# A change to a kernel

A Trainium2 kernel in raw Bass. Each change is traced through the code before it is run; then its result is given, and at the end why.

## The inputs

From the reference program:

~~~python
D_MODEL = 1024
BATCH = 1
SEQ = 256
DEPTH = 2
N_HEADS = 8
HEAD_DIM = 64
ATTN_WIDTH = N_HEADS * HEAD_DIM
ROT_DIM = HEAD_DIM // 4
ROPE_THETA = 500000.0
MOBA_BLOCK = 256
MOBA_TOPK = 3
Q_CHUNK = 32
CONV_WIDTH = D_MODEL // 2
CONV_KERNEL = 31
D_FF = 4 * D_MODEL
IN_COLS = 3 * ATTN_WIDTH + 2 * CONV_WIDTH + 2 * D_MODEL
DN_ALPHA = (2 * DEPTH) ** 0.25
DN_BETA = (8 * DEPTH) ** -0.25
ADA_SCALE = 0.1
LN_EPS = 1e-5
NEG_INF = -1e30
BLOCK = 128
A_HEADS = 8
A_PATTERNS = ((128, 1), (512, 4), (2048, 16))
A_WIDTH = A_HEADS * HEAD_DIM
B_HEADS = 4
B_QK_DIM = HEAD_DIM
B_V_DIM = 2 * HEAD_DIM
B_WIDTH = B_HEADS * B_V_DIM
C_HEADS = 8
C_Q_RANK = 768
C_KV_RANK = 256
C_NOPE = 64
C_ROPE = 32
C_V = 64
C_WIDTH = C_HEADS * C_V
ROPE_THETA_2 = 10000.0
REL_BUCKETS = 32
REL_MAX_DIST = 2048
IN_SIZES = (A_WIDTH, A_WIDTH, A_WIDTH,
            2 * B_HEADS * B_QK_DIM, 2 * B_HEADS * B_QK_DIM, B_WIDTH,
            C_Q_RANK, C_KV_RANK, C_ROPE)
N_BRANCH = 3
EPS = 1e-6
def setup_inputs(seed=0):
    out = dict(first_inputs(seed))
    for name, value in second_inputs(seed + 1).items():
        if name != "x":
            out[name + "_2"] = value
    return out
def setup_inputs(seed=0):
    import zlib
    import numpy as np
    out = dict(_drawn_inputs(seed))
    spreads = {}
    factors = {'conv_dw_b': 3.523,
     'conv_ln_g': 8.0,
     'conv_ln_b': 8.0,
     'lambda_q2_2': 3.32,
     'mla_q_norm_g_2': 8.0,
     'mla_kv_norm_g_2': 3.379}
    for name, (base, spread) in spreads.items():
        noise = np.random.default_rng([zlib.crc32(name.encode()), seed]).standard_normal(out[name].shape)
        drawn = base * np.exp(spread * noise) if base else spread * noise
        out[name] = __import__('jax').numpy.asarray(drawn.astype(out[name].dtype))
    for name, factor in factors.items():
        out[name] = (out[name] * factor).astype(out[name].dtype)
    return out
~~~

## The kernel

This version passes the check below. Parts that the changes do not touch are left out, as marked.

~~~python
from contextlib import ExitStack
import concourse.bass as bass
import numpy as np
from concourse import mybir
F32 = mybir.dt.float32
F32R = mybir.dt.float32r
I32 = mybir.dt.int32
ALU = mybir.AluOpType
ACT = mybir.ActivationFunctionType
AX = mybir.AxisListType.X
P = 128
SEQ = 256
TOKS = SEQ // P
D = 1024
DC = D // P
LAYERS = 2
NT = 512
KG = 2
RING = 4
HEADS, HD = 8, 64
AW = HEADS * HD
# ... lines 22 to 26 left out
RH = ROT // 2
# ... lines 28 to 33 left out
TRI = 3 * P
IN2 = 4128
IN2_W, IN2_T = 344, 12
QR, KVR = 768, 256
NOPE, ROPE, CV = 64, 32, 64
QH = NOPE + ROPE
FF2 = 2816
HT = 256
# ... lines 42 to 55 left out
    def count(self, extra=0, times=1):
        value = (self.k + extra) * times
        for r, step in self.regs:
            value = r * (step * times) + value
        return value
# ... lines 61 to 64 left out
class Weights:
    def __init__(self, nc, ctx, tag, dmas, before=None, groups=0, tiles=0):
        sb = lambda n, dt: ctx.enter_context(nc.sbuf_tensor(n, [P, RING, KG * NT], dt))
        sem = lambda n: ctx.enter_context(nc.semaphore(n))
# ... lines 69 to 85 left out
        for place, src in parts:
            sp.dma_start(place(self.raw[:, s, :]), src).then_inc(self.raw_in[s], 16)
    def split_hi(self, act, pos, cols=KG * NT):
# ... lines 89 to 92 left out
    def split_lo(self, dve, pos, cols=KG * NT):
# ... lines 94 to 97 left out
    def part(self, pe, pos, lhs, k0, width, chunks, tok, out, first, last, tile_end=True):
        s = pos.slot(RING)
        lhs_hi, lhs_lo = lhs
        if tok == 0:
            pe.wait_ge(self.lo_done, pos.count(RING + 1 + self.groups))
        for c in range(chunks):
            a_hi = lhs_hi[:, k0 + c, tok * P:(tok + 1) * P]
            a_lo = lhs_lo[:, k0 + c, tok * P:(tok + 1) * P]
            w_hi = self.hi[:, s, c * width:(c + 1) * width]
            w_lo = self.lo[:, s, c * width:(c + 1) * width]
            pe.matmul(out, a_hi, w_hi, start=first and c == 0, stop=False)
            pe.matmul(out, a_hi, w_lo, start=False, stop=False)
            mm = pe.matmul(out, a_lo, w_hi, start=False, stop=last and c == chunks - 1)
        if last and tile_end and tok == 0:
            mm.then_inc(self.tile0_done, 1)
        if tok == TOKS - 1:
            mm.then_inc(self.used, 1)
        return mm
# ... lines 116 to 137 left out
    def multiply(self, pe, pos, lhs, k0, width, chunks, outs, first, last, tile_end=True,
                 vacant=None, between=None):
        for tok, out in enumerate(outs):
# ... lines 141 to 149 left out
        for tok, out in enumerate(outs):
# ... lines 151 to 160 left out
    def columns(self, pe, pos, rhs, k0, outs, first, last, vacant=None):
# ... lines 162 to 186 left out
    def wait_used(self, eng, group):
        eng.wait_ge(self.used, group.count(RING + 1 + self.groups))
class Turns:
    def __init__(self, nc, ctx, ident, before=None, turns=0, splits=0):
        sem = lambda n: ctx.enter_context(nc.semaphore(n))
# ... lines 192 to 217 left out
    def take(self, act, pos, out, rows=P, cols=NT, scale=1.0, view=None):
# ... lines 219 to 222 left out
    def take_hi(self, act, pos, out, cols=NT, scale=1.0, view=None):
# ... lines 224 to 227 left out
    def take_lo(self, dve, pos, split, out, hi, cols=NT, scale=1.0, view=None):
# ... lines 229 to 233 left out
class Heads:
    def __init__(self, nc, ctx, sems, tag, score_banks, turn_banks, mask=None):
        sb = lambda n, s: ctx.enter_context(nc.sbuf_tensor(f"{n}_{tag}", s, F32))
        sem = lambda n: sems.enter_context(nc.semaphore(f"{n}_{tag}"))
# ... lines 238 to 247 left out
        self.S, self.T = score_banks, turn_banks
# ... lines 249 to 340 left out
T_IN, T_FF = IN1 // NT, FF1 // NT
# ... lines 342 to 344 left out
PAIRS = HEADS // 2
G_IN, G_SQ, G_HALF = T_IN * 4, 8, 4
G1 = G_IN + 2 * G_HALF + G_SQ + T_FF * 8
# ... lines 348 to 368 left out
def first_block(nc, sems, dr, x_res, W, T, prod, acc, prod_free, mix_g, mix_in, hide, ones, small, load_constants, consts_in,
                bias_rows):
    ctx = ExitStack()
    with ctx:
        sb = lambda n, s, dt=F32: ctx.enter_context(nc.sbuf_tensor(n, s, dt))
        sem = lambda n: sems.enter_context(nc.semaphore(n))
# ... lines 375 to 377 left out
        uT = (sb("uT_hi", [P, DC, SEQ], F32R), sb("uT_lo", [P, DC, SEQ], F32R))
        aT = (sb("aT_hi", [P, 4, SEQ], F32R), sb("aT_lo", [P, 4, SEQ], F32R))
        cT = tuple(part[:, 4:8, :] for part in uT)
        proj = sb("proj", [P, TOKS, IN1])
# ... lines 382 to 384 left out
        r_rows, h_rows = proj[:, :, 2 * D + NT:3 * D], proj[:, :, 3 * D:3 * D + NT]
        ada_raw = sb("ada_raw", [P, 4, D])
        ada_acc = proj[:, 0, 0:D]
# ... lines 388 to 391 left out
        ada_first = sb("ada_first", [P, 2, D])
        ada_rest = sb("ada_rest", [P, 4, D])
# ... lines 394 to 408 left out
        trig = sb("trig", [P, 2, TOKS, RH])
# ... lines 410 to 418 left out
        gate2_in, gate2_used = [sem(f"gate2_in{slot}") for slot in range(2)], sem("gate2_used")
        passed = sem("passed")
        ada_summed, ada_taken = sem("ada_summed"), sem("ada_taken")
# ... lines 422 to 426 left out
        vec_in, u_ready, u2_ready = sem("vec_in"), sem("u_ready"), sem("u2_ready")
# ... lines 428 to 432 left out
        squared, hidden_hi, hidden_lo = sem("squared"), sem("hidden_hi"), sem("hidden_lo")
        ln_stats, ln_rstd, x_normed, x_ready = sem("ln_stats"), sem("ln_rstd"), sem("x_normed"), sem("x_ready")
        FIRST = [(v, k) for k in range(6) for v in (1, 0)] + [(1, 6), (1, 7), (0, 6), (0, 7)]
        HALVES = 2 + PAIRS
        SUMS, FILLS, BIASES = HALVES + 3, 4 * HALVES + 2 * DC, HALVES + 1
        def layer(r, const, per):
            return Pos(const, (r, per))
        def half_tile(l, f, b):
            return layer(l, 2 * (f - 1) + b, 2 * (T_FF - 1))
        def in_pair(l, t, const, per, step):
            return Pos(const + step * t, (l, per)) if isinstance(t, int) else Pos(const, (l, per), (t, step))
        def sync(sp):
# ... lines 445 to 465 left out
            for l in range(LAYERS):
                ls = slice(l, l + 1)
                w_in, w_up, w_down = dr["w_in"][ls], dr["w_up"][ls], dr["w_down"][ls]
                def in_tile(t, pos):
                    for g in range(4):
                        weights(pos + g, w_in, g * KG * P, bass.ds(t * NT, NT) if not isinstance(t, int)
                                else slice(t * NT, (t + 1) * NT))
# ... lines 473 to 516 left out
                def gate2_rows(k):
                    n = layer(l, k, T_FF)
                    sp.wait_ge(gate2_used, n.count(1))
                    sp.dma_start(gate2_raw[n.slot(2)], ada_chunks(l, k, 1, slice(5 * D, 6 * D)).rearrange("p a n -> p (a n)")).then_inc(gate2_in[n.slot(2)], 16)
# ... lines 521 to 525 left out
                if l < LAYERS - 1:
                    sp.wait_ge(first_zero, l + 1)
                    for v in range(2):
                        sp.dma_start(ada_first[0:1, v, :], dr["b_ada"][l + 1:l + 2, v * D:(v + 1) * D]).then_inc(next_b_in, 16)
                else:
                    sp.dma_start(mix_g[:, :], dr["ln_mix_g_2"][0:1, :].to_broadcast([P, D])).then_inc(mix_in, 16)
                ada_bias(layer(l, HALVES, SUMS), l, slice(5 * D, 6 * D), ada_b[0:1, :])
                if l < LAYERS - 1:
# ... lines 534 to 545 stand in the diff
                pool.wait_ge(ready, n)
                pool.tensor_tensor(var_eps[:, tok:tok + 1], mv[:, tok, 1:2], eps, ALU.add)
                pool.drain()
                pool.tensor_tensor(rstd[:, tok:tok + 1], var_eps[:, tok:tok + 1], half_neg, ALU.pow).then_inc(done, 1)
            bias_rows.send(pool)
            for l in range(LAYERS):
                pool.wait_ge(x_ready, layer(l, 0, TOKS).count(1))
                settle(pool, passed)
                ls = slice(l, l + 1)
                pool.dma_start(conv_rows[0:CONV_K, :], dr["conv_dw_w"][ls].rearrange("a k c -> (a k) c")).then_inc(vec_in, 16)
                pool.dma_start(conv_rows[CONV_K:CONV_K + 1, :], dr["conv_dw_b"][ls, :]).then_inc(vec_in, 16)
                for n, name in enumerate(("conv_ln_g", "conv_ln_b")):
                    pool.dma_start(cln_vec[:, n, :], dr[name][ls, :].to_broadcast([P, CW])).then_inc(vec_in, 16)
# ... lines 559 to 562 left out
                for n, name in enumerate(("ln_mix_g", "ln_mix_b")):
                    pool.dma_start(ln_vec[:, n, :], dr[name][ls, :].to_broadcast([P, D])).then_inc(vec_in, 16)
                for m in range(2):
                    if m == 1:
                        pool.wait_ge(x_normed, layer(l, 0, 1).count(1))
                        settle(pool, passed)
                        for n, name in enumerate(("ln_ffn_g", "ln_ffn_b")):
                            pool.dma_start(ln_vec[:, n, :], dr[name][ls, :].to_broadcast([P, D])).then_inc(vec_in, 16)
                    for tok in range(TOKS):
                        norm_rstd(layer(l, 2 * m + tok, 2 * TOKS).count(1), ln_stats, ln_rstd, tok)
        def scalar(act):
            def split(pos, n=4):
                for g in range(n):
                    W.split_hi(act, pos + g)
            def take_tile(tile, last_group, outs, func=ACT.Copy, scale=1.0, done=None):
                for tok, out in enumerate(outs):
                    W.wait_tile(act, tok, tile, last_group)
                    act.activation(out, prod[tok][:, :], func, scale=scale).then_inc(prod_free[tok], 1)
            def hpad_take(c, l):
                T.take(act, layer(l, F_GLU[c], F_ALL), hpad[:, c % 2, CONV_K - 1:], cols=SEQ, scale=0.5)
            def ada_take(n, out, banks):
                act.wait_ge(ada_summed, n.count(3))
                for h, bank in enumerate(banks):
                    a = act.copy(out[:, h * NT:(h + 1) * NT], bank[:, :])
                a.then_inc(ada_taken, 1)
# ... lines 588 to 598 left out
            for l in range(LAYERS):
# ... lines 600 to 656 left out
                def pair(t):
                    last = isinstance(t, int)
# ... lines 659 to 700 left out
                for n in range(4):
                    T.take_hi(act, layer(l, F_U2 + n, F_ALL),
# ... lines 703 to 708 stand in the diff
                        if f > 1:
                            act.wait_ge(squared, half_tile(l, f - 1, tok).count(1))
                            act.wait_ge(hidden_hi, half_tile(l, f - 1, tok).count(1))
# ... lines 712 to 717 stand in the diff
                        split(before + 5, 2)
                        sums(0)
# ... lines 720 to 726 stand in the diff
                    else:
                        W.wait_used(act, before + 3)
                        for b in range(2):
                            act.wait_ge(prod_free[b], tile.count(2))
                            act.activation(aT[0][:, 2 * b:2 * b + 2, :].rearrange("p c t -> p (c t)"), r_rows[:, b, :], ACT.Square)\
                               .then_inc(hidden_hi, 1)
                hidden(0, layer(l, N_TILES - T_FF, N_TILES), layer(l, at + 3, G1), layer(l, F_H, F_ALL), layer(l, at + 4, G1), 0)
                for f in range(1, T_FF):
# ... lines 735 to 742 stand in the diff
                    W.split_lo(dve, pos + g)
            def first_chunk(i, k, cols=slice(0, D)):
# ... lines 745 to 803 left out
            for l in range(LAYERS):
                first = lambda v: ada_first[:, v, :]
                dve.wait_ge(consts_in, 48)
                def take_u_lo(n):
                    place = lambda p: p[:, 4 * (n % 2):4 * (n % 2) + 4, n // 2 * P:(n // 2 + 1) * P]
# ... lines 809 to 970 left out
                for j in range(2):
# ... lines 972 to 982 left out
                    if j == 0:
                        for n in range(2):
                            place = lambda p: p[:, :, n * P:(n + 1) * P]
# ... lines 986 to 988 left out
                for j in range(2):
# ... lines 990 to 1008 left out
                    for tok in range(TOKS):
                        place = lambda p: p[:, 4 * j:4 * j + 4, tok * P:(tok + 1) * P]
# ... lines 1011 to 1034 left out
                def take_u2_lo(n):
                    place = lambda p: p[:, 4 * (n % 2):4 * (n % 2) + 4, n // 2 * P:(n // 2 + 1) * P]
# ... lines 1037 to 1054 left out
                def gate2_chunk(f):
                    n = layer(l, f, T_FF)
                    dve.wait_ge(gate2_in[n.slot(2)], n.over(2).count(1, 16))
                    if f == 0:
                        dve.wait_ge(ada_b_in, layer(l, HALVES, BIASES).count(1, 16))
                    dve.scalar_tensor_tensor(ada_acc, gate2_raw[n.slot(2)], c_act[:, f:f + 1], ada_acc if f > 0 else ada_b[:, :],
                                             ALU.mult, ALU.add).then_inc(gate2_used, 1)
                def next_chunk(k):
                    for v in range(2):
                        n = layer(l, 4 * HALVES + 2 * k + v, FILLS)
# ... lines 1065 to 1067 left out
                        dve.scalar_tensor_tensor(ada_first[:, v, :], ada_raw[:, n.slot(4), :], c_act[:, k:k + 1], ada_first[:, v, :],
                                                 ALU.mult, ALU.add).then_inc(ada_used[v], 1)
                    if k == DC - 1:
# ... lines 1071 to 1076 stand in the diff
                            dve.wait_ge(hidden_lo, half_tile(l, f - 1, tok).count(1))
                        dve.wait_ge(prod_free[tok], tile.count(2))
# ... lines 1079 to 1094 stand in the diff
                            place = lambda p: p[:, :, tok * P:(tok + 1) * P]
# ... lines 1096 to 1107 stand in the diff
                x_itself(0)
                split(layer(l, at + 6, G1), 2)
                hidden(layer(l, N_TILES - T_FF, N_TILES), layer(l, F_H, F_ALL), layer(l, S_H, S_ALL))
                dve.drain()
                for f in range(1, T_FF):
                    for g in range(0, 4, 2):
                        split(Pos(at + g, (l, G1), (f, 8)), 2)
                        if f == 1 and l < LAYERS - 1:
                            next_chunk(g // 2)
                    hidden(Pos(N_TILES - T_FF, (l, N_TILES), (f, 1)), None, None, f, Pos(at + 4, (l, G1), (f, 8)))
# ... lines 1118 to 1124 stand in the diff
                    dve.drain()
                    dve.tensor_tensor(shift1, shift1, u_rows[:, 1, :], ALU.add)
                    dve.drain()
                else:
                    dve.wait_ge(mix_in, 16)
# ... lines 1130 to 1136 stand in the diff
                    else:
                        W.wait_used(dve, layer(l, G1 - 3 + 2 * j, G1))
                    residual(j, tok, acc[2 * j + tok][:, :], 3)
            def first_h(tok, h):
                cols = slice(h * NT, (h + 1) * NT)
                if h == 0:
                    dve.wait_ge(ln_rstd, layer(LAYERS - 1, TOKS + tok, 2 * TOKS).count(1))
                normed(u_rows[:, tok, cols], x_res[:, tok, cols], tok, ada_first[:, 1, cols], ada_first[:, 0, cols]).then_inc(u_ready, 1)
# ... lines 1145 to 1148 left out
        def tensor(pe):
            def vacated(tile_n):
                return lambda tok: pe.wait_ge(prod_free[tok], tile_n.count(1))
# ... lines 1152 to 1155 left out
            def sum_rows(banks, rows, last=False):
                for h, bank in enumerate(banks):
                    mm = pe.matmul(bank[:, :], ones[:, :], rows[:, h * NT:(h + 1) * NT], start=True, stop=last)
                if last:
                    mm.then_inc(ada_summed, 1)
# ... lines 1161 to 1167 left out
            for i, (v, k) in enumerate(FIRST):
# ... lines 1169 to 1173 left out
                for h in range(2):
                    mm = pe.matmul(acc[2 + h][:, :], c_wide[:, k, :], first_raw[i][:, h * NT:(h + 1) * NT],
                                   start=k == 0, stop=k == DC - 1)
                mm.then_inc(first_used, 1)
                if k < 4:
                    if k == 0:
                        pe.wait_ge(first_b_in, 16)
                    bank, at = ((2, D), (3, D + NT), (0, 0), (1, NT))[k]
# ... lines 1182 to 1185 left out
            for l in range(LAYERS):
# ... lines 1187 to 1201 left out
                def mod_rows(m):
                    for i in range(4):
                        pe.wait_ge(ada_in[i], layer(l, 4 * m + i, FILLS).over(4).count(1, 16))
                        for k in range(2 * i, 2 * i + 2):
                            c = k % 4 * 32
                            mm = pe.matmul(acc[0][c:c + 32, :], c_wide[:, k, 0:32], ada_raw[:, i, k % 2 * NT:(k % 2 + 1) * NT],
# ... lines 1208 to 1241 left out
                def pair(t):
                    last = isinstance(t, int)
# ... lines 1244 to 1307 left out
                for tok in range(TOKS):
                    for i, (j, g) in enumerate(OUT_ORDER[4:8]):
                        W.part(pe, layer(l, at + 4 + i, G1), uT, KG * g, NT, KG, tok, (outs, late)[j][tok], False, g == 3)
# ... lines 1311 to 1314 left out
                def hidden_turn():
                    for tok in range(TOKS):
                        pe.wait_ge(h_ready, layer(l, tok, TOKS).count(1))
# ... lines 1318 to 1324 stand in the diff
                    if first:
                        for tok in range(TOKS):
# ... lines 1327 to 1332 stand in the diff
                                vacated(layer(l + 1, 0, N_TILES))(tok)
                            next_rows(1)
                        for g in range(2):
                            W.multiply(pe, pos + (2 * j + g), aT, KG * g, NT, KG,
# ... lines 1337 to 1344 left out
                def step(f):
                    up, nt = layer(l, at + 4 + 8 * f, G1), layer(l, N_TILES - T_FF + 1 + f, N_TILES)
# ... lines 1347 to 1350 left out
                    W.columns(pe, up + 2, uT, 4, outs, False, False)
                    W.columns(pe, up + 3, uT, 6, outs, False, True)
# ... lines 1353 to 1368 stand in the diff
            def first_h(n):
                pe.wait_ge(u_ready, 4 * LAYERS + n + 1)
# ... lines 1371 to 1374 left out
QA, KA, VA, QB, KB, VB, CQ = (n * AW for n in range(7))
CKV = CQ + QR
KR = CKV + KVR
UQ_W, UKV = QR // 2, CV * 2 * HEADS
LAT_TILES = 4
# ... lines 1380 to 1388 left out
G2 = G2_FF + HTILES * 6
# ... lines 1390 to 1402 left out
S2_M = S2_B + BH
S2_U2 = S2_M + 4
# ... lines 1405 to 1411 stand in the diff
    return Pos(F2_A + 2 * n if b <= 2 else F2_B + (3 * b - 2 if b < BH + 2 else 2 * b + BH), (l, F2))
def out_turn(l, b):
    return Pos(F2_B + 6 + 3 * b, (l, F2))
class BiasRows:
    def __init__(self, nc, ctx, dr, scratch):
        sem = lambda n: ctx.enter_context(nc.semaphore(n))
        self.dr, self.scratch = dr, scratch
        self.tables_in, self.summed, self.copied, self.in_dram = (
# ... lines 1420 to 1424 left out
    def load(self, sp):
        for place, src in ((self.buckets, self.dr["bias_rows"]), (self.table[0:BUCKETS, :], self.dr["rel_bias_table_2"]),
                           (self.table[BUCKETS:BUCKETS + 2, :], self.dr["bias_kinds"])):
            sp.dma_start(place, src).then_inc(self.tables_in, 16)
    def multiply(self, pe, bank):
        pe.wait_ge(self.tables_in, 48)
        pe.matmul(bank[0:AH + BH, 0:REL], self.table, self.buckets, start=True, stop=True).then_inc(self.summed, 1)
    def copy(self, act, bank):
        act.wait_ge(self.summed, 1)
        act.copy(self.rows, bank[0:AH + BH, 0:REL]).then_inc(self.copied, 1)
    def send(self, pool):
        pool.wait_ge(self.copied, 1)
        pool.dma_start(self.scratch, self.rows).then_inc(self.in_dram, 16)
def second_block(nc, sems, dr, out, scratch, bias_rows, x_res, W, T, prod, acc, prod_free, mix_g, mix_in, x_sq, x_squares, x_rstd,
                 hide, small):
    ctx = ExitStack()
    with ctx:
        sb = lambda n, s, dt=F32: ctx.enter_context(nc.sbuf_tensor(n, s, dt))
        sem = lambda n: sems.enter_context(nc.semaphore(n))
        ident = T.ident
        H = Heads(nc, ctx, sems, "b", acc[0:2], acc[2:4])
        uT = (sb("hT_hi", [P, DC, SEQ], F32R), sb("hT_lo", [P, DC, SEQ], F32R))
        aT = (sb("yaT_hi", [P, 4, SEQ], F32R), sb("yaT_lo", [P, 4, SEQ], F32R))
        bT = (sb("ybT_hi", [P, 4, SEQ], F32R), sb("ybT_lo", [P, 4, SEQ], F32R))
        cT = tuple(part[:, 4:8, :] for part in uT)
        proj = sb("proj_b", [P, TOKS, IN2])
        h_rows, y_rows, u2_rows = (proj[:, :, 0:D] for _ in range(3))
# ... lines 1452 to 1458 left out
        lat_g = sb("lat_g", [P, QR + KVR])
        sub_g = sb("sub_g", [P, 2 * HD])
        lam_vec, lam_prod = sb("lam_vec", [P, 4, HD]), sb("lam_prod", [P, 2, HD])
        lam_const = sb("lam_const", [P, 2])
        lam_sum, lam_exp = sb("lam_sum", [P, 2]), sb("lam_exp", [P, 2])
        lam_neg = sb("lam_neg", [P, 1])
        trig = sb("trig_b", [P, TOKS, ROPE])
        rope_tmp = [proj[:, 0, n * HT:(n + 1) * HT].rearrange("p (t h e) -> p t h e", t=TOKS, h=HEADS)
                    for n in range(4)]
        rope_tmp_k = [gates[:, 1, n * ROPE:(n + 1) * ROPE].rearrange("p (t e) -> p t e", t=TOKS) for n in range(4)]
        yb_rows = sb("yb_rows", [P, TOKS, 2 * HD])
        lat_squares, lat_rstd = sb("lat_squares", [P, 4]), sb("lat_rstd", [P, 4])
        sub_sq = sb("sub_sq", [P, TOKS * P])
# ... lines 1472 to 1479 stand in the diff
        lam_ready, lam_exped = sem("lam_ready"), sem("lam_exped")
        h_ready, lat_ready, u2_ready = sem("h_ready_b"), sem("lat_ready"), sem("u2_ready_b")
# ... lines 1482 to 1486 left out
        first_banks = [prod, acc[0:2], acc[2:4], prod]
# ... lines 1488 to 1491 left out
        def layer(r, const, per):
            return Pos(const, (r, per))
# ... lines 1494 to 1497 left out
        def take_bias(copy, eng, b):
            eng.wait_ge(bias_turned, b + 1)
            rows = acc[b % 4][:, :].rearrange("p (h k) -> p h k", h=2)
            copy(bias[:, 2 * b:2 * b + 2, P:TRI], rows)
            return copy(bias[:, 2 * b:2 * b + 2, 0:P], rows[:, :, P:SEQ]).then_inc(bias_out, 1)
        def taken_tiles(eng, tok, tile_n, extra):
            eng.wait_ge(prod_free[tok], tile_n.count(extra + TILES1))
        def sync(sp):
            def rows(pos, src, row, col, width):
                part = lambda c: ((lambda place: place[:, c * width:(c + 1) * width]),
                                  src[:, bass.ds(row + c * P, P), col].rearrange("a p n -> (a p) n"))
                W.load(sp, pos, part(0), part(1))
            for l in range(LAYERS):
# ... lines 1511 to 1519 stand in the diff
                    sp.dma_start(mix_g[:, :], row("ln_mix_g", D)).then_inc(mix_in, 16)
# ... lines 1521 to 1543 stand in the diff
                    for g in range(3):
                        rows(layer(l, G2_UQ + 3 * t + g, G2), ws["w_uq"], g * KG * P, bass.ds(t * UQ_W, UQ_W), UQ_W)
                for t in range(2):
                    for c in range(2):
                        part = lambda h: ((lambda place: place[:, h * HT:(h + 1) * HT]),
# ... lines 1549 to 1561 left out
                def gate_up(k, pos):
                    for g in range(4):
                        part = lambda h, name: (
# ... lines 1565 to 1578 left out
            sp.wait_ge(vec_free, LAYERS)
# ... lines 1580 to 1617 left out
        def scalar(act):
            def split(pos, n, cols=KG * NT):
                for g in range(n):
                    W.split_hi(act, pos + g, cols)
# ... lines 1622 to 1642 left out
            for l in range(LAYERS):
# ... lines 1644 to 1679 left out
                else:
                    for t in range(LAT_TILES):
                        if t > 0:
                            split(layer(l, 4 + 4 * t, G2), 3, KG * IN2_W)
                        take_scaled(layer(l, t, N2), layer(l, 3 + 4 * t, G2), in_cols(t + (IN2_T - LAT_TILES)), IN2_W, first_banks[t])
                        if t > 0:
                            split(layer(l, 7 + 4 * t, G2), 1, KG * IN2_W)
                def in_step(t, at, tile):
                    split(at, 3, KG * IN2_W)
# ... lines 1689 to 1697 stand in the diff
                for tok in range(TOKS):
                    sq = mean_squares(proj[:, tok, CKV:CKV + KVR], KVR, 2 + tok)
                sq.then_inc(lat_sq_done, 1)
                for t in range(1, IN2_T - LAT_TILES - 1):
# ... lines 1702 to 1707 stand in the diff
                    split(layer(l, G2_UQ + 2 * tok, G2), 2 - tok, KG * UQ_W)
                take_scaled(layer(l, IN2_T - 1, N2), layer(l, G2_UQ - 1, G2), in_cols(IN2_T - LAT_TILES - 1), IN2_W)
# ... lines 1710 to 1827 left out
        def vector(dve, last_residual, first_h, last_x):
            def split(pos, n, cols=KG * NT):
                for g in range(n):
                    W.split_lo(dve, pos + g, cols)
            def rms(out, rows, scale, g):
                return dve.scalar_tensor_tensor(out, rows, scale, g, ALU.mult, ALU.mult)
# ... lines 1834 to 1856 left out
            for l in range(LAYERS):
# ... lines 1858 to 1865 left out
                def take_h_lo(n):
                    place = lambda p: p[:, 4 * (n % 2):4 * (n % 2) + 4, n // 2 * P:(n // 2 + 1) * P]
                    T.take_lo(dve, layer(l, n, F2), layer(l, n, S2), place(uT[1]), place(uT[0]), view=four)
                if l == 0:
# ... lines 1870 to 1888 left out
                    dve.drain().then_inc(first_left, 1)
                    split(layer(l, 9, G2), 3, KG * IN2_W)
                else:
# ... lines 1892 to 1900 left out
                    take_h_lo(2)
                    split(layer(l, 3, G2), 1, KG * IN2_W)
# ... lines 1903 to 1932 stand in the diff
                        lat = (aT, bT)[n % 2]
                        T.take_lo(dve, layer(l, F2_LAT + n, F2), layer(l, S2_LAT + n, S2), place(lat[1]), place(lat[0]), view=four)
                    split(layer(l, G2_UQ + 2 * tok, G2), 2, KG * UQ_W)
                two_cols = lambda col: proj[:, :, col:col + 2 * AW].rearrange("p t (x c) -> p t x c", x=2)
                dve.wait_ge(x_rstd_done, layer(l, TOKS - 1, 2 * TOKS).count(1))
                for tok in range(TOKS):
                    taken_tiles(dve, tok, layer(l, IN2_T - 1, N2), 2)
# ... lines 1940 to 1946 left out
                def branch_a(t, last):
# ... lines 1948 to 1951 left out
                    row = lambda a, at: a[:, at, :] if last else flat(a[:, bass.ds(at, 1), :])
# ... lines 1953 to 1970 left out
                if l == 0:
                    dve.wait_ge(bias_out, 6)
# ... lines 1973 to 2090 left out
                def take_hidden(fill, split_n, out):
                    for tok in range(TOKS):
                        place = lambda p: p[:, 0:2, tok * P:(tok + 1) * P]
# ... lines 2094 to 2131 left out
        def tensor(pe, first_h):
# ... lines 2133 to 2157 left out
            def reverse_bias(b):
                pe.wait_ge(bias_in, 16 * (b + 1))
                if b >= 4:
                    pe.wait_ge(bias_out, 4)
                for h in range(2):
                    mm = pe.matmul(acc[b % 4][:, h * SEQ:(h + 1) * SEQ], flip, bias_flipped[:, 2 * b + h, :], start=True, stop=True)
                mm.then_inc(bias_turned, 1)
            for l in range(LAYERS):
# ... lines 2166 to 2176 left out
                for t in range(1, LAT_TILES):
                    banks = [bank[:, 0:IN2_W] for bank in first_banks[t]]
# ... lines 2179 to 2181 left out
                for t in range(LAT_TILES, IN2_T - 1):
                    tile(layer(l, 4 * t, G2), layer(l, t, N2), uT, 0, 4, IN2_W)
# ... lines 2184 to 2190 stand in the diff
                def latent_turns(tok):
                    for n in range(2 * tok, 2 * tok + 2):
                        pe.wait_ge(lat_ready, layer(l, tok, TOKS).count(1))
                        rows_turn(layer(l, F2_LAT + n, F2), proj[:, tok, CQ:KR], 4 * (n % 2))
# ... lines 2195 to 2367 left out
        consts_in = ctx.enter_context(nc.semaphore("consts_in"))
        mix_g, mix_in = sb("mix_g", [P, D]), ctx.enter_context(nc.semaphore("mix_g_in"))
        x_sq, x_squares, x_rstd = sb("x_sq", [P, 2, TOKS]), sb("x_squares", [P, TOKS]), sb("x_rstd", [P, 3, TOKS])
        bank = lambda n: ctx.enter_context(nc.psum_tensor(n, [P, NT], F32))
        prod, acc = [bank(f"prod{t}") for t in range(TOKS)], [bank(f"acc{n}") for n in range(4)]
        prod_free = [ctx.enter_context(nc.semaphore(f"prod_free{t}")) for t in range(TOKS)]
# ... lines 2374 to 2377 left out
        bias_rows = BiasRows(nc, ctx, dr, scratch)
# ... lines 2379 to 2413 left out
    pos = np.arange(SEQ)
# ... lines 2415 to 2441 left out
def kernel(**inputs):
# ... lines 2443 to 2445 left out
    arrays, dr = {}, {}
# ... lines 2447 to 2449 left out
        dr[name] = nc.dram_tensor(f"in_{name}_dram", a.shape, mybir.dt.from_np(a.dtype), kind="ExternalInput").ap()
    out = nc.dram_tensor("out_0_dram", (1, SEQ, D), F32, kind="ExternalOutput").ap()
    scratch = nc.dram_tensor("bias_rows_dram", (AH + BH, REL), F32, kind="Internal").ap()
# ... lines 2453 to 2455 left out
~~~

## The check

Each version is built for the chip and then run in the instruction-level simulator with its race detector on. The run must end, and the outputs must be finite and agree with the reference within bounds. A version can fail by a data race, a semaphore race, a deadlock, NaN or inf, wrong values, a read of memory that it has not written, or a refusal by the build. The simulator fills memory that was never written with NaN and refuses most reads of bytes that still belong to an earlier tile. The race detector takes semaphore waits and drains, with what follows from them, as order. Queue order serves between TensorE's matmuls and transposes, except in the row-tile case below; on another engine it does not order a compute instruction's write after an earlier compute instruction's read, whatever the distance. It also counts as data races, when nothing orders them, two engines on one PSUM bank and 32-partition quadrant, reads included; two matmuls from different row tiles of one tiling mode into one bank and quadrant; and two Pool instructions in which different Q7 cores both read or both write the same 16 partitions, the cores being counted from each operand's start partition. A wait on an engine's compute instruction covers its earlier compute instructions. Most reads of SBUF or PSUM bytes last written under another tensor's name are refused, padding included.

## Change 1, to the kernel above

~~~diff
--- before.py
+++ after.py
@@ -534,12 +534,14 @@
                     next_first(0)
                 sp.wait_ge(merged, layer(l, 3, 4).count(1))
                 gate2_rows(0)
+                gate2_rows(1)
                 for f in range(T_FF - 1):
                     if l < LAYERS - 1:
                         next_first(f + 1)
                     up(f + 1, Pos(at + 4, (l, G1), (f, 8)))
-                    gate2_rows(f + 1)
                     down(f, Pos(at + 8, (l, G1), (f, 8)))
+                    if f < T_FF - 2:
+                        gate2_rows(f + 2)
                 down(T_FF - 1, layer(l, at + 4 + 8 * (T_FF - 1), G1))
         def gpsimd(pool):
             def norm_rstd(n, ready, done, tok):
@@ -703,6 +705,7 @@
                               uT[0][:, 4 * (n % 2):4 * (n % 2) + 4, n // 2 * P:(n // 2 + 1) * P],
                               view=lambda s: s.rearrange("p (c t) -> p c t", c=4))
                 at += 4
+                gate2_n = layer(l, HALVES, SUMS)
                 def hidden(f, tile, last_group, fill, before, after, sums=None):
                     split(before, 3)
                     for tok in range(TOKS):
@@ -712,6 +715,13 @@
                         W.wait_tile(act, tok, tile, last_group)
                         act.activation(r_rows[:, tok, :], prod[tok][:, :], ACT.Relu).then_inc(prod_free[tok], 1)
                     split(before + 3, 1)
+                    if f == T_FF - 1:
+                        W.wait_used(act, last_group)
+                        for b in range(2):
+                            act.wait_ge(prod_free[b], tile.count(2))
+                            act.activation(uT[0][:, 2 * b:2 * b + 2, :].rearrange("p c t -> p (c t)"), r_rows[:, b, :], ACT.Square)\
+                               .then_inc(hidden_hi, 1)
+                        ada_take(gate2_n, ada_rest[:, 3, :], T.bank)
                     if sums:
                         split(before + 4, 1)
                         sums(1)
@@ -720,7 +730,9 @@
                         split(before + 7, 1)
                     else:
                         split(before + 4, after)
-                    if f == 0:
+                    if f == T_FF - 1:
+                        pass
+                    elif f == 0:
                         for tok in range(TOKS):
                             T.take_hi(act, fill + tok, aT[0][:, :, tok * P:(tok + 1) * P],
                                       view=lambda s: s.rearrange("p (c t) -> p c t", c=4))
@@ -735,8 +747,7 @@
                     last = f == T_FF - 1 and l < LAYERS - 1
                     hidden(f, Pos(N_TILES - T_FF, (l, N_TILES), (f, 1)), Pos(at - 1, (l, G1), (f, 8)),
                            None, Pos(at, (l, G1), (f, 8)), 4,
-                           (lambda v: ada_take(layer(l, HALVES + 1 - v, SUMS), ada_first[:, v, :], prod)) if last else None)
-                ada_take(layer(l, SUMS - 1 if l < LAYERS - 1 else HALVES, SUMS), ada_rest[:, 3, :], prod)
+                           (lambda v: ada_take(layer(l, HALVES + 2 - v, SUMS), ada_first[:, v, :], prod)) if last else None)
         def vector(dve):
             def split(pos, n=4):
                 for g in range(n):
@@ -1071,6 +1082,13 @@
                         dve.drain().then_inc(next_done, 1)
                     elif k < 2:
                         dve.drain()
+                def hidden_low(f, place_in):
+                    for b in range(2):
+                        place = lambda p: p[:, 2 * b:2 * b + 2, :].rearrange("p c t -> p (c t)")
+                        dve.wait_ge(squared, half_tile(l, f, b).count(1))
+                        dve.wait_ge(hidden_hi, half_tile(l, f, b).count(1))
+                        dve.tensor_tensor(place(place_in[1]), h_rows[:, b, :], place(place_in[0]).bitcast(F32), ALU.subtract)\
+                           .then_inc(hidden_lo, 1)
                 def hidden(tile, fill, split_n, f=0, after=None):
                     for tok in range(TOKS):
                         if f > 1:
@@ -1079,16 +1097,19 @@
                         dve.tensor_tensor(h_rows[:, tok, :], r_rows[:, tok, :], r_rows[:, tok, :], ALU.mult)\
                            .then_inc(squared if f > 0 else h_ready, 1)
                     if f == T_FF - 1:
-                        gate2_chunk(f)
+                        hidden_low(f, uT)
+                        split(after)
+                        return
                     if after:
                         split(after)
                     else:
                         x_itself(1)
                         dve.drain().then_inc(x_normed, 1)
-                    if f < T_FF - 1:
-                        gate2_chunk(f)
+                    gate2_chunk(f)
+                    if f == T_FF - 2:
+                        gate2_chunk(f + 1)
                     if l < LAYERS - 1:
-                        if 0 < f < T_FF - 1:
+                        if f > 0:
                             next_chunk(f + 1)
                     if f == 0:
                         for tok in range(TOKS):
@@ -1096,12 +1117,7 @@
                             T.take_lo(dve, fill + tok, split_n + tok, place(aT[1]), place(aT[0]),
                                       view=lambda s: s.rearrange("p (c t) -> p c t", c=4))
                     else:
-                        for b in range(2):
-                            place = lambda p: p[:, 2 * b:2 * b + 2, :].rearrange("p c t -> p (c t)")
-                            dve.wait_ge(squared, half_tile(l, f, b).count(1))
-                            dve.wait_ge(hidden_hi, half_tile(l, f, b).count(1))
-                            dve.tensor_tensor(place(aT[1]), h_rows[:, b, :], place(aT[0]).bitcast(F32), ALU.subtract)\
-                               .then_inc(hidden_lo, 1)
+                        hidden_low(f, aT)
                 def x_itself(tok):
                     normed(x_res[:, tok, :], x_res[:, tok, :], tok, ln_vec[:, 0, :], ln_vec[:, 1, :])
                 split(layer(l, at + 4, G1), 2)
@@ -1118,7 +1134,7 @@
                     dve.drain()
                 dve.wait_ge(vec_in, layer(l, 8, 8).count(0, 16))
                 if l < LAYERS - 1:
-                    dve.wait_ge(ada_taken, layer(l, HALVES + 1, SUMS).count(3))
+                    dve.wait_ge(ada_taken, layer(l, HALVES + 2, SUMS).count(3))
                     shift1, scale1 = (ada_first[:, v, :] for v in range(2))
                     dve.scalar_tensor_tensor(u_rows[:, 1, :], scale1, 1.0, ln_vec[:, 1, :], ALU.add, ALU.mult)
                     dve.scalar_tensor_tensor(scale1, scale1, 1.0, ln_vec[:, 0, :], ALU.add, ALU.mult)
@@ -1130,7 +1146,7 @@
                     for v in range(2):
                         dve.tensor_tensor(ada_first[:, v, :], ln_vec[:, 1 - v, :], mix_g[:, :], ALU.mult)
                     dve.drain()
-                dve.wait_ge(ada_taken, layer(l, SUMS - 1 if l < LAYERS - 1 else HALVES, SUMS).count(3))
+                dve.wait_ge(ada_taken, layer(l, HALVES, SUMS).count(3))
                 def last_residual(tok, j, l=l, residual=residual):
                     if tok == 0:
                         dve.wait_ge(down0_done, layer(l, j, 2).count(1))
@@ -1318,7 +1334,8 @@
                         rows_turn(layer(l, F_H + tok, F_ALL), h_rows[:, tok, :], 0)
                 def next_rows(v):
                     pe.wait_ge(next_done, l + 1)
-                    pe.wait_ge(ada_taken, layer(l, HALVES - v, SUMS).count(3))
+                    if v == 0:
+                        pe.wait_ge(ada_taken, layer(l, HALVES + 1, SUMS).count(3))
                     sum_rows(prod, ada_first[:, v, :], True)
                 def down(pos, f, sums=False):
                     first = f == 0
@@ -1327,6 +1344,9 @@
                             T.taken(pe, layer(l, F_H + tok, F_ALL))
                     else:
                         pe.wait_ge(hidden_lo, half_tile(l, f, 1).count(1))
+                    if f == T_FF - 2:
+                        pe.wait_ge(gate2_used, layer(l, T_FF - 1, T_FF).count(3))
+                        sum_rows(T.bank, ada_acc, True)
                     for j in range(2):
                         if sums and j == 1:
                             for tok in range(TOKS):
@@ -1353,16 +1373,13 @@
                     down(up + 4, f, f == T_FF - 2 and l < LAYERS - 1)
                 for f in range(T_FF - 1):
                     step(f)
-                pe.wait_ge(gate2_used, layer(l, T_FF - 1, T_FF).count(3))
-                if l < LAYERS - 1:
-                    pe.wait_ge(ada_taken, layer(l, HALVES + 1, SUMS).count(3))
-                sum_rows(prod, ada_acc, True)
+                pe.wait_ge(ada_taken, layer(l, HALVES, SUMS).count(3))
                 for tok in range(TOKS):
                     for j in range(2):
                         for g in range(2):
                             if tok == 0 and j == 0:
                                 pe.wait_ge(hidden_lo, half_tile(l, T_FF - 1, g).count(1))
-                            mm = W.part(pe, layer(l, G1 - 4 + 2 * j + g, G1), aT, KG * g, NT, KG, tok,
+                            mm = W.part(pe, layer(l, G1 - 4 + 2 * j + g, G1), uT, KG * g, NT, KG, tok,
                                         acc[2 * j + tok][:, :], False, g == 1, tile_end=False)
                         if tok == 0:
                             mm.then_inc(down0_done, 1)
@@ -1405,7 +1422,7 @@
 S2_H = S2_U2 + 4
 S2 = S2_H + 2 * HTILES
 PER = PAIRS + BH + PAIRS
-N_VEC = 8
+N_VEC = 6
 GROUPS1, TILES1, TURNS1, SPLITS1 = (LAYERS * n for n in (G1, N_TILES, F_ALL, S_ALL))
 def qk_turn(l, n):
     b = n - PAIRS
@@ -1472,8 +1489,9 @@
         sub_squares, sub_rstd = sb("sub_squares", [P, TOKS]), sb("sub_rstd", [P, TOKS])
         flip = proj[:, 1, 2 * D + REL:2 * D + REL + P]
         bias_flipped = gates[:, 1, :].rearrange("p (h k) -> p h k", h=AH + BH)
-        consts_in, bias_in, bias_turned, bias_out = (sem(n) for n in ("consts_in_b", "bias_in", "bias_turned", "bias_out"))
-        vec_in, late_in = sem("vec_in_b"), sem("late_in")
+        flip_in, trig_in, bias_in, bias_turned, bias_out = (
+            sem(n) for n in ("flip_in", "trig_in", "bias_in", "bias_turned", "bias_out"))
+        lat_g_in, vec_in, late_in = sem("lat_g_in"), sem("vec_in_b"), sem("late_in")
         vec_free, first_left = sem("vec_free"), sem("first_left")
         x_halves, x_sq_done, x_rstd_done = sem("x_halves"), sem("x_sq_done"), sem("x_rstd_done")
         lat_sq_done, lat_rstd_done = sem("lat_sq_done"), sem("lat_rstd_done")
@@ -1511,9 +1529,11 @@
                 ls = slice(l, l + 1)
                 ws = {n: dr[n + "_2"][ls] for n in ("w_in", "w_uq", "w_ukv", "w_gate", "w_br_a", "w_br_b", "w_br_c",
                                                     "w_o", "w_ffn_gate", "w_ffn_up", "w_ffn_down")}
-                def in_tile(t, pos):
+                def in_tile(t, pos, vectors=None):
                     for g in range(4):
                         rows(pos + g, ws["w_in"], g * KG * P, bass.ds(t * IN2_W, IN2_W), IN2_W)
+                        if vectors:
+                            vectors(t, g)
                 row = lambda name, n: dr[name + "_2"][ls, :].to_broadcast([P, n])
                 if l > 0:
                     sp.wait_ge(vec_free, l)
@@ -1521,23 +1541,29 @@
                 for t in range(LAT_TILES):
                     in_tile(IN2_T - LAT_TILES + t, layer(l, 4 * t, G2))
                 in_tile(0, layer(l, 4 * LAT_TILES, G2))
-                if l == 0:
-                    sp.wait_ge(first_left, 1)
-                    sp.dma_start(flip, dr["flip"]).then_inc(consts_in, 16)
-                    sp.dma_start(trig[:, :, :], dr["trig_2"].rearrange("(t p) e -> p t e", p=P)).then_inc(consts_in, 16)
-                    sp.wait_ge(bias_rows.in_dram, 16)
-                sp.dma_start(lat_g[:, 0:QR], row("mla_q_norm_g", QR)).then_inc(vec_in, 16)
-                sp.dma_start(lat_g[:, QR:QR + KVR], row("mla_kv_norm_g", KVR)).then_inc(vec_in, 16)
-                for n, name in enumerate(("lambda_q1", "lambda_q2", "lambda_k1", "lambda_k2")):
-                    sp.dma_start(lam_vec[:, n, :], row(name, HD)).then_inc(vec_in, 16)
-                sp.dma_start(lam_const[:, :], dr["lam_const"][ls, :].to_broadcast([P, 2])).then_inc(vec_in, 16)
-                sp.dma_start(sub_g[:, :], row("diff_subln_g", 2 * HD)).then_inc(vec_in, 16)
+                def vectors(t, g):
+                    if t == 1 and g == 1 and l == 0:
+                        sp.dma_start(trig[:, :, :], dr["trig_2"].rearrange("(t p) e -> p t e", p=P)).then_inc(trig_in, 16)
+                    if t == 1 and g == 3:
+                        sp.dma_start(lat_g[:, 0:QR], row("mla_q_norm_g", QR)).then_inc(lat_g_in, 16)
+                    if t == 2 and g == 1:
+                        sp.dma_start(lat_g[:, QR:QR + KVR], row("mla_kv_norm_g", KVR)).then_inc(lat_g_in, 16)
+                    if t == 2 and g == 3:
+                        sp.dma_start(lam_const[:, :], dr["lam_const"][ls, :].to_broadcast([P, 2])).then_inc(vec_in, 16)
+                        sp.dma_start(sub_g[:, :], row("diff_subln_g", 2 * HD)).then_inc(vec_in, 16)
+                    if t == 3:
+                        name = ("lambda_q1", "lambda_q2", "lambda_k1", "lambda_k2")[g]
+                        sp.dma_start(lam_vec[:, g, :], row(name, HD)).then_inc(vec_in, 16)
                 for t in range(1, IN2_T - LAT_TILES):
+                    if l == 0 and t == 1:
+                        sp.wait_ge(first_left, 1)
+                        sp.dma_start(flip, dr["flip"]).then_inc(flip_in, 16)
+                        sp.wait_ge(bias_rows.in_dram, 16)
                     if l == 0 and t <= BIAS_PARTS:
                         b = t - 1
                         sp.dma_start(bias_flipped[:, 2 * b:2 * b + 2, :],
                                      bass.AP(tensor=scratch.tensor, offset=2 * b * REL, ap=[[1, P], [REL, 2], [1, SEQ]])).then_inc(bias_in, 16)
-                    in_tile(t, layer(l, 4 * (LAT_TILES + t), G2))
+                    in_tile(t, layer(l, 4 * (LAT_TILES + t), G2), vectors)
                 sp.dma_start(gates[:, 0, :], row("b_gate", 3 * D)).then_inc(late_in, 16)
                 sp.dma_start(ffn_g[:, :], row("ln_ffn_g", D)).then_inc(late_in, 16)
                 for t in range(2):
@@ -1689,9 +1715,6 @@
                     take_scaled(tile, at + (-1), in_cols(t), IN2_W)
                     split(at + 3, 1, KG * IN2_W)
                 in_step(0, layer(l, 4 + 4 * LAT_TILES, G2), layer(l, LAT_TILES, N2))
-                act.wait_ge(lam_ready, layer(l, 0, 1).count(1))
-                act.activation(lam_exp[:, :], lam_sum[:, :], ACT.Exp).then_inc(lam_exped, 1)
-                act.drain()
                 for tok in range(TOKS):
                     mean_squares(proj[:, tok, CQ:CQ + QR], QR, tok)
                 act.drain()
@@ -1702,6 +1725,9 @@
                     in_step(t, layer(l, 4 + 4 * (LAT_TILES + t), G2), layer(l, LAT_TILES + t, N2))
                     if l == 0 and t % 2 == 0:
                         take_bias(act.copy, act, t - 1)
+                    if t == 5:
+                        act.wait_ge(lam_ready, layer(l, 0, 1).count(1))
+                        act.activation(lam_exp[:, :], lam_sum[:, :], ACT.Exp).then_inc(lam_exped, 1)
                 for tok in range(TOKS):
                     for n in range(2 * tok, 2 * tok + 2):
                         T.take_hi(act, layer(l, F2_LAT + n, F2), (aT, bT)[n % 2][0][:, :, tok * P:(tok + 1) * P], view=four)
@@ -1903,30 +1929,31 @@
                     take_h_lo(3)
                 with dve.Fori(2 if l == 0 else 0, LAT_TILES) as t:
                     split(Pos(4, (l, G2), (t, 4)), 4, KG * IN2_W)
-                dve.wait_ge(vec_in, layer(l, N_VEC, N_VEC).count(0, 16))
-                dve.tensor_tensor(lam_prod[:, :, :], lam_vec[:, 0:2, :], lam_vec[:, 2:4, :], ALU.mult)
-                dve.tensor_scalar(sub_g[:, :], sub_g[:, :], lam_const[:, 1:2], None, ALU.mult)
-                dve.drain()
-                dve.tensor_reduce(lam_sum[:, :], lam_prod[:, :, :], AX, ALU.add).then_inc(lam_ready, 1)
-                split(layer(l, 4 + 4 * LAT_TILES, G2), 4, KG * IN2_W)
-                dve.wait_ge(lam_exped, layer(l, 0, 1).count(1))
-                dve.scalar_tensor_tensor(lam_neg[:, :], lam_exp[:, 1:2], lam_exp[:, 0:1], lam_const[:, 0:1],
-                                         ALU.subtract, ALU.add)
-                split(layer(l, 8 + 4 * LAT_TILES, G2), 1, KG * IN2_W)
-                dve.wait_ge(lat_rstd_done, layer(l, 0, 1).count(1))
-                for tok in range(TOKS):
-                    rms(proj[:, tok, CQ:CKV], proj[:, tok, CQ:CKV], lat_rstd[:, tok:tok + 1], lat_g[:, 0:QR])
-                    rms(proj[:, tok, CKV:KR], proj[:, tok, CKV:KR], lat_rstd[:, 2 + tok:3 + tok], lat_g[:, QR:])\
-                        .then_inc(lat_ready, 1)
                 cos, sin = trig[:, :, 0:ROPE // 2], trig[:, :, ROPE // 2:]
-                dve.wait_ge(consts_in, 16 * 2)
-                split(layer(l, 9 + 4 * LAT_TILES, G2), 3, KG * IN2_W)
-                for t in range(2, IN2_T - LAT_TILES - 1):
+                for t in range(IN2_T - LAT_TILES - 1):
                     split(layer(l, 4 + 4 * (LAT_TILES + t), G2), 4, KG * IN2_W)
-                    if l == 0 and t % 2 == 0:
+                    if l == 0 and t % 2 == 0 and t > 0:
                         take_bias(dve.tensor_copy, dve, t - 2)
                     if t == 2:
+                        dve.wait_ge(trig_in, 16)
                         rope(dve, proj[:, :, KR:], cos, sin, ROPE // 2, rope_tmp_k)
+                    if t == 3:
+                        dve.wait_ge(lat_g_in, layer(l, 2, 2).count(0, 16))
+                        dve.wait_ge(lat_rstd_done, layer(l, 0, 1).count(1))
+                        for tok in range(TOKS):
+                            rms(proj[:, tok, CQ:CKV], proj[:, tok, CQ:CKV], lat_rstd[:, tok:tok + 1], lat_g[:, 0:QR])
+                            rms(proj[:, tok, CKV:KR], proj[:, tok, CKV:KR], lat_rstd[:, 2 + tok:3 + tok], lat_g[:, QR:])\
+                                .then_inc(lat_ready, 1)
+                    if t == 4:
+                        dve.wait_ge(vec_in, layer(l, N_VEC, N_VEC).count(0, 16))
+                        dve.tensor_tensor(lam_prod[:, :, :], lam_vec[:, 0:2, :], lam_vec[:, 2:4, :], ALU.mult)
+                        dve.tensor_scalar(sub_g[:, :], sub_g[:, :], lam_const[:, 1:2], None, ALU.mult)
+                        dve.drain()
+                        dve.tensor_reduce(lam_sum[:, :], lam_prod[:, :, :], AX, ALU.add).then_inc(lam_ready, 1)
+                    if t == 6:
+                        dve.wait_ge(lam_exped, layer(l, 0, 1).count(1))
+                        dve.scalar_tensor_tensor(lam_neg[:, :], lam_exp[:, 1:2], lam_exp[:, 0:1], lam_const[:, 0:1],
+                                                 ALU.subtract, ALU.add)
                 for tok in range(TOKS):
                     for n in range(2 * tok, 2 * tok + 2):
                         place = lambda p: p[:, :, tok * P:(tok + 1) * P]
@@ -2184,7 +2211,7 @@
                     b = t - LAT_TILES - 1
                     if l == 0 and 0 <= b < BIAS_PARTS:
                         if b == 0:
-                            pe.wait_ge(consts_in, 16 * 2)
+                            pe.wait_ge(flip_in, 16)
                             for tok in range(TOKS):
                                 taken_tiles(pe, tok, layer(l, 2, N2), 2)
                         reverse_bias(b)
~~~

### Trace

1. Hunks, in order.
- sync, block 1: `gate2_rows(1)` is hoisted, and `gate2_rows(f + 2)` follows `down(f)`. Touches `gate2_raw`, `gate2_in`, `gate2_used`.
- scalar, block 1: for f = 7 the squares go to `uT[0]` chunks 0..3, then `ada_take(gate2_n, ada_rest[:, 3, :], T.bank)`. The sum indices become HALVES for gate2 and HALVES+1, HALVES+2 for the next rows.
- vector, block 1: `hidden_low(f, place_in)` is factored out. `gate2_chunk(7)` moves to directly behind `gate2_chunk(6)`. `next_chunk` condition becomes `f > 0`. Waits on `ada_taken` are renumbered.
- tensor, block 1: the gate2 sum goes to `T.bank` before down(6), and the last down reads `uT`. `next_rows(1)` loses its `ada_taken` wait.
- block 2: `N_VEC` 8 to 6; `consts_in` becomes `flip_in` and `trig_in`; `lat_g_in` is new. Vector loads are spread over the tiles; rms and lambda work move inside the split loops.

2. SP rows. T_FF = 4096/512 = 8. `gate2_rows(k)` waits `gate2_used >= n.count(1)`. The completion of chunk 7 is waited for elsewhere as `count(3)`, so the semaphore carries an offset of 2, and count(1) means chunk n-2 is used. For l=0: k=0 waits 1, k=1 waits 2, k=2 (issued after down(0)) waits 3, meaning chunk 0 used. The last issue is f=5, k=7, waiting 8, meaning chunk 5 used. Chunks 0..7 are each issued once. What else lies on `gate2_raw` is left out; both early rows follow the `merged` wait.

3. DVE order of `gate2_chunk`. For f=0..5, `gate2_chunk(f)` runs once in each `hidden`. At f=6: `gate2_chunk(f)`, then `if f == T_FF - 2: gate2_chunk(f + 1)`. Each call issues `scalar_tensor_tensor(ada_acc, gate2_raw[...], c_act[...], ada_acc, ...)`, which reads and writes `ada_acc` = `proj[:, 0, 0:D]`. Question: what orders chunk 7's read after chunk 6's write?

4. The only waits in chunk 7 are `gate2_in[n.slot(2)]` (the `f == 0` branch is not taken). That semaphore is raised by the DMA of chunk 7, which SP issues after chunk 5 is used (step 2) and which never waited for chunk 6. Chunk 6's completion increments `gate2_used`, but DVE does not wait on it. No drain stands between the calls.

5. Comparison with the earlier chunks. Chunk 0 to 1: `dve.drain()` follows `hidden(...)` for f=0. Chunk 1 to 2: `hidden(2)` begins with `dve.wait_ge(hidden_lo, half_tile(l, 1, tok))`, raised by DVE's own subtracts behind chunk 1, so it covers chunk 1. Middle trip, chunk 4 to 5: the same wait with f=5. Formerly chunk 7 sat behind the wait on `hidden_lo` of f=6, itself behind chunk 6. The move takes chunk 7 in front of that wait. `next_chunk` likewise has `elif k < 2: dve.drain()`, precisely where accumulations lack such a wait.

6. Does DVE queue order suffice? The Trainium skill's VectorE page says that the pipeline flush does not make a same-engine read-after-write safe, and that a consumer can see the tail of the producer's output stale. The check counts waits and drains as order and grants queue order to TensorE. Here the two are adjacent with full overlap of `[P, D]`. The pair is unordered on every schedule, in both layers: a race, read after write and write after write.

7. Does anything earlier fail? PE at f=6 waits `hidden_lo` of f=6 and `gate2_used` of chunk 7. DVE issues chunks 6 and 7 before `hidden_low(6, aT)`, so both arrive. ACT in hidden(7) waits for `W.wait_used(last_group)` and for `ada_summed` of HALVES. PE raises the latter before down(6)'s matmuls, so ACT's later split of `before + 4` is not needed first. No cycle.

8. Sum numbering. PE order for l=0: gate2 (HALVES), next_rows(1) (HALVES+1), next_rows(0) (HALVES+2). ACT takes gate2, then sums(1) at HALVES+2-1, then sums(0) at HALVES+2. These agree. `next_rows(1)` writes `prod`, whose `vacated` wait still precedes it.

9. `uT` reuse. ACT writes chunks 0..3 after `W.wait_used(act, last_group)`, the last group that reads `uT` in the up tile. DVE writes `uT[1]` after `hidden_hi`, which follows that wait. PE waits `hidden_lo` before reading. Ordered. The last use of `T.bank` before the gate2 sum is in partly left-out code; the printed `T.taken` stands in down(0).

10. Block 2. `vectors` runs for t=1..7: trig and flip load after `first_left`. `lat_g_in` gets 2 increments a layer and `layer(l, 2, 2).count(0, 16)` asks 32 and 64. `vec_in` gets lam_const, sub_g and four lambdas, six, matching `N_VEC`. DVE's loop covers t=0..6: lam_ready at 4, ACT's Exp at 5, lam_neg at 6, so no cycle. Rms waits `lat_rstd_done`, after the squares have read `proj`. The multiply and `tensor_reduce` keep their drain.

11. Weighing. The copies, counts and bank order hold as far as printed. The one fault is chunk 7 reading `ada_acc` right behind chunk 6's write with neither drain nor a wait covering it. It is met in layer 0 on any schedule, before any value comparison. The forecast is a data race reported on `proj` between the two DVE accumulations.

Verdict before the run: it fails with a data race (chance of passing: 6 in 100).

### Result

The version failed with a data race.

~~~text
RaceCondition: Single-core race (core 0)
READ(proj) without proper synchronization with prior op WRITE(proj) which is DVE instruction #442, but this READ is only synchronized with DVE instructions through #435.
Prior Instruction I-5713 : DVE TensorScalarPtr wait:S[gate2_in0]>=64 out=[dt.float32@proj_set:[[9216, 128], [1, 1024]]] in=[dt.float32@proj_set+3584:[[9216, 128], [1, 1024]], dt.float32@c_act_set+6:[[8, 128], [1, 1]], dt.float32@proj_set:[[9216, 128], [1, 1024]]] op0=AluOpType.mult reverse0=False op1=AluOpType.add reverse1=False apply_transpose=False is_tensor_scalar_addr=False is_scalar_tensor_tensor=True is_tensor_tensor_scan=False negate_second_output=False  update:S[gate2_used]++1
Current Instruction I-5715 : DVE TensorScalarPtr wait:S[gate2_in1]>=64 out=[dt.float32@proj_set:[[9216, 128], [1, 1024]]] in=[dt.float32@proj_set+8192:[[9216, 128], [1, 1024]], dt.float32@c_act_set+7:[[8, 128], [1, 1]], dt.float32@proj_set:[[9216, 128], [1, 1024]]] op0=AluOpType.mult reverse0=False op1=AluOpType.add reverse1=False apply_transpose=False is_tensor_scalar_addr=False is_scalar_tensor_tensor=True is_tensor_tensor_scan=False negate_second_output=False  update:S[gate2_used]++1
~~~

## Trying a fix

Step 4 of the trace found this fault: instruction #442 (I-5713, `c_act_set+6`) is chunk 6's write, and I-5715 (`c_act_set+7`) is chunk 7's read, synchronized only through #435. A `dve.drain()` inside the `T_FF - 2` branch orders just this pair.

~~~diff
--- before.py
+++ after.py
@@ -1108,4 +1108,5 @@
                     gate2_chunk(f)
                     if f == T_FF - 2:
+                        dve.drain()
                         gate2_chunk(f + 1)
                     if l < LAYERS - 1:
~~~

The drain puts chunk 6's write of `ada_acc` before chunk 7's read and write in both layers. It changes no semaphore count and waits only for DVE's own work, so it adds no cycle. The risk lies in what the first fault hid: the early use of `T.bank`, the last squares in `uT`, and block 2's moved rms and removed ACT drain, parts of which rest on left-out lines. The printed waits appear to cover them. Chance of passing: 82 in 100.

The patched version passed the check.

The run confirms that `dve.drain()` in the `T_FF - 2` branch closes the reported race and that no second fault stops the check; the patched version was not run on a chip. It is a cure. The text before the patch says that the drain "orders just this pair"; in fact it holds chunk 7 until all earlier DVE work has finished, of which chunk 6 is the part that was missing. A wait on `gate2_used` for chunk 6 would also serve. The change otherwise stays whole.

## Why change 1 failed

The rule that decides the case comes from the check and the message: DVE queue order is not order here, so a read of `ada_acc` after an earlier accumulation needs a wait or a drain that covers it. In the passing kernel chunk 7 ran in `hidden` for f = 7, behind `dve.wait_ge(hidden_lo, half_tile(l, f - 1, tok).count(1))`, which DVE raised after chunk 6.

On a chip the harm is unclear. The VectorE page denies that the pipeline flush makes a same-engine read-after-write safe, but its stale cases are a scalar operand and a read starting at the tail. Here both stream the same 1024 columns in the same order, which is neither of those cases, and no version was run on a chip.

The trace in hindsight. Steps 3 to 5 decided it, and they hold. So do the recounts: in layer 0 the last row load waits 8, `lat_g_in` asks 32 and 64, `vec_in` has six increments, and the sums run HALVES, HALVES+1, HALVES+2. Step 2's offset of 2 in `gate2_used` was inferred from `count(3)`, its source being left out. Steps 8 and 9 lean on partly left-out uses of `prod` and `T.bank`. The patched version keeps the other hunks, so the simulator settles those doubts and step 10's for the check, though not for the chip.

To carry over. When an accumulation step is moved up next to its predecessor on VectorE, find the wait or drain that used to lie between the two and check that one still does, in every layer. A DMA wait covers that predecessor only as far as the issuing engine had waited before it issued the DMA.
